# Final norm shared between three engines, plus reordering around the norms: mean matmuls, low-part order, held-back split piece, earlier drain of an SSM block

A Trainium2 kernel in raw Bass, reviewed for correctness before it was run.

## The reference

~~~python
import math
import jax, jax.numpy as jnp
from jax import lax
import numpy as np
D_MODEL = 2048
BATCH = 1
SEQ = 256
DEPTH = 2
N_MIXERS = 2
N_ATTN_LAYERS = (DEPTH + 1) // 2
N_SSM_LAYERS = DEPTH // 2
N_HEADS = 16
HEAD_DIM = D_MODEL // N_HEADS
DILATED_GROUPS = ((128, 1), (512, 4), (2048, 16))
N_DGROUPS = len(DILATED_GROUPS)
ATTN_BLOCK = 128
QK_COLS = N_DGROUPS * N_HEADS * HEAD_DIM
V_COLS = N_HEADS * HEAD_DIM
ATTN_IN_COLS = 2 * QK_COLS + V_COLS
SSM_GROUP = 16
SSM_NGROUPS = D_MODEL // SSM_GROUP
SSM_STATE = 64
STEP_MIN = 0.001
STEP_MAX = 0.1
D_FF = 5632
CONV_W = 3
EPS = 1e-6
kernel_name = "hybrid_dilated_attn_s5_convffn_adaln"
def rms_norm(x, g):
    xf = x.astype(jnp.float32)
    y = xf * lax.rsqrt(jnp.mean(xf * xf, axis=-1, keepdims=True) + EPS)
    return (y * g.astype(jnp.float32)).astype(x.dtype)
def alibi_slopes():
    return 2.0 ** (-8.0 * jnp.arange(1, N_HEADS + 1, dtype=jnp.float32) / N_HEADS)
def dilated_branch(q, k, v, window, dilation):
    B, T, H, dh = q.shape
    blk = ATTN_BLOCK
    span = window // dilation
    L = -(-T // dilation)
    nb = -(-L // blk)
    Lp = nb * blk
    Tp = Lp * dilation
    def to_classes(a):
        a = jnp.pad(a, ((0, 0), (0, Tp - T), (0, 0), (0, 0)))
        a = a.reshape(B, Lp, dilation, H, dh).transpose(0, 2, 1, 3, 4)
        return a.reshape(B, dilation, nb, blk, H, dh)
    def with_prev(a):
        prev = jnp.pad(a, ((0, 0), (0, 0), (1, 0), (0, 0), (0, 0), (0, 0)))[:, :, :-1]
        return jnp.concatenate([prev, a], axis=3)
    qb = to_classes(q)
    kk = with_prev(to_classes(k))
    vv = with_prev(to_classes(v))
    s = jnp.einsum('brnqhc,brnkhc->brnhqk', qb, kk,
                   preferred_element_type=jnp.float32) * (HEAD_DIM ** -0.5)
    qi = jnp.arange(blk)[:, None]
    kj = jnp.arange(2 * blk)[None, :]
    dist = blk + qi - kj
    nidx = jnp.arange(nb)[:, None, None]
    valid = (dist >= 0) & (dist <= span) & (nidx * blk + kj - blk >= 0)
    bias = -alibi_slopes()[:, None, None] * (dist * dilation).astype(jnp.float32)
    s = jnp.where(valid[:, None], s + bias, -jnp.inf)
    m = jnp.max(s, axis=-1, keepdims=True)
    e = jnp.exp(s - m)
    den = jnp.sum(e, axis=-1, keepdims=True)
    lse = (m + jnp.log(den))[..., 0]
    p = e / den
    o = jnp.einsum('brnhqk,brnkhc->brnqhc', p, vv.astype(jnp.float32))
    o = o.reshape(B, dilation, Lp, H, dh).transpose(0, 2, 1, 3, 4).reshape(B, Tp, H, dh)[:, :T]
    lse = lse.transpose(0, 1, 2, 4, 3).reshape(B, dilation, Lp, H).transpose(0, 2, 1, 3)
    lse = lse.reshape(B, Tp, H)[:, :T]
    return o, lse
def dilated_attention(h, w_in, w_out):
    B, T, _ = h.shape
    proj = h @ w_in
    q, k, v = jnp.split(proj, [QK_COLS, 2 * QK_COLS], axis=-1)
    q = q.reshape(B, T, N_DGROUPS, N_HEADS, HEAD_DIM)
    k = k.reshape(B, T, N_DGROUPS, N_HEADS, HEAD_DIM)
    v = v.reshape(B, T, N_HEADS, HEAD_DIM)
    outs, lses = [], []
    for g, (window, dilation) in enumerate(DILATED_GROUPS):
        o, l = dilated_branch(q[:, :, g], k[:, :, g], v, window, dilation)
        outs.append(o)
        lses.append(l)
    wts = jax.nn.softmax(jnp.stack(lses, axis=0), axis=0)
    o = sum(wts[g][..., None] * outs[g] for g in range(N_DGROUPS))
    return o.reshape(B, T, V_COLS).astype(h.dtype) @ w_out
def _ssm_combine(left, right):
    a1r, a1i, b1r, b1i = left
    a2r, a2i, b2r, b2i = right
    return (a2r * a1r - a2i * a1i,
            a2r * a1i + a2i * a1r,
            a2r * b1r - a2i * b1i + b2r,
            a2r * b1i + a2i * b1r + b2i)
def _s5_core(ug, lb_re, lb_im, bb_re, bb_im, c_re, c_im):
    T = ug.shape[0]
    bu_re = jnp.einsum('tgc,gpc->tgp', ug, bb_re)
    bu_im = jnp.einsum('tgc,gpc->tgp', ug, bb_im)
    ar = jnp.broadcast_to(lb_re, (T,) + lb_re.shape)
    ai = jnp.broadcast_to(lb_im, (T,) + lb_im.shape)
    _, _, xr, xi = lax.associative_scan(_ssm_combine, (ar, ai, bu_re, bu_im), axis=0)
    return jnp.einsum('tgp,gcp->tgc', xr, c_re) - jnp.einsum('tgp,gcp->tgc', xi, c_im)
def s5_mixer(h, w_in, log_step, a_re, a_im, b_re, b_im, c_re, c_im, d_skip, w_gate, w_out):
    B, T, _ = h.shape
    f32 = jnp.float32
    u = (h @ w_in).astype(f32)
    ug = u.reshape(B, T, SSM_NGROUPS, SSM_GROUP)
    step = jnp.exp(log_step.astype(f32))[:, None]
    lr, li = a_re.astype(f32), a_im.astype(f32)
    mag = jnp.exp(lr * step)
    ang = li * step
    lb_re = mag * jnp.cos(ang)
    lb_im = mag * jnp.sin(ang)
    nr, ni = lb_re - 1.0, lb_im
    den = lr * lr + li * li
    coef_re = ((nr * lr + ni * li) / den)[..., None]
    coef_im = ((ni * lr - nr * li) / den)[..., None]
    br, bi = b_re.astype(f32), b_im.astype(f32)
    bb_re = coef_re * br - coef_im * bi
    bb_im = coef_re * bi + coef_im * br
    cr, ci = c_re.astype(f32), c_im.astype(f32)
    y = lax.map(lambda us: _s5_core(us, lb_re, lb_im, bb_re, bb_im, cr, ci), ug)
    y = y.reshape(B, T, D_MODEL) + d_skip.astype(f32) * u
    g = jax.nn.gelu(y).astype(h.dtype)
    g = g * jax.nn.sigmoid(g @ w_gate)
    return g @ w_out
def conv_ffn(h, w_up, conv_w, conv_b, w_down):
    T = h.shape[1]
    a = h @ w_up
    ap = jnp.pad(a, ((0, 0), (CONV_W - 1, 0), (0, 0)))
    a = conv_b + sum(conv_w[j] * ap[:, j:j + T] for j in range(CONV_W))
    gate, up = jnp.split(a, 2, axis=-1)
    return (jax.nn.silu(gate) * up) @ w_down
def setup_inputs(seed: int = 0) -> dict:
    key = jax.random.key(seed)
    ks = iter(jax.random.split(key, 32))
    f32 = jnp.float32
    def nrm(shape, std):
        return std * jax.random.normal(next(ks), shape, f32)
    D, F, G, P, C = D_MODEL, D_FF, SSM_NGROUPS, SSM_STATE, SSM_GROUP
    NA, NB = N_ATTN_LAYERS, N_SSM_LAYERS
    x = nrm((BATCH, SEQ, D), 1.0)
    c = nrm((BATCH, D), 1.0)
    ada_w = nrm((DEPTH, D, 6 * D), 0.3 * D ** -0.5)
    ada_b = nrm((DEPTH, 6 * D), 0.01)
    norm1_g = 1.0 + nrm((DEPTH, D), 0.05)
    norm2_g = 1.0 + nrm((DEPTH, D), 0.05)
    attn_w_in = nrm((NA, D, ATTN_IN_COLS), D ** -0.5)
    attn_w_out = nrm((NA, V_COLS, D), V_COLS ** -0.5)
    ssm_w_in = nrm((NB, D, D), D ** -0.5)
    ssm_log_step = jax.random.uniform(next(ks), (NB, G), f32,
                                      minval=math.log(STEP_MIN), maxval=math.log(STEP_MAX))
    ssm_a_re = -0.5 * jnp.exp(nrm((NB, G, P), 0.05))
    ssm_a_im = jnp.pi * jnp.arange(P, dtype=f32) + nrm((NB, G, P), 0.01)
    ssm_b_re = nrm((NB, G, P, C), (2.0 * C) ** -0.5)
    ssm_b_im = nrm((NB, G, P, C), (2.0 * C) ** -0.5)
    ssm_c_re = nrm((NB, G, C, P), P ** -0.5)
    ssm_c_im = nrm((NB, G, C, P), P ** -0.5)
    ssm_d = nrm((NB, D), 0.5)
    ssm_w_gate = nrm((NB, D, D), D ** -0.5)
    ssm_w_out = nrm((NB, D, D), D ** -0.5)
    ffn_w_up = nrm((DEPTH, D, 2 * F), D ** -0.5)
    ffn_conv_w = nrm((DEPTH, CONV_W, 2 * F), CONV_W ** -0.5)
    ffn_conv_b = nrm((DEPTH, 2 * F), 0.01)
    ffn_w_down = nrm((DEPTH, F, D), F ** -0.5)
    final_norm_g = 1.0 + nrm((D,), 0.05)
    return {"x": x, "c": c, "ada_w": ada_w, "ada_b": ada_b,
            "norm1_g": norm1_g, "norm2_g": norm2_g,
            "attn_w_in": attn_w_in, "attn_w_out": attn_w_out,
            "ssm_w_in": ssm_w_in, "ssm_log_step": ssm_log_step,
            "ssm_a_re": ssm_a_re, "ssm_a_im": ssm_a_im,
            "ssm_b_re": ssm_b_re, "ssm_b_im": ssm_b_im,
            "ssm_c_re": ssm_c_re, "ssm_c_im": ssm_c_im,
            "ssm_d": ssm_d, "ssm_w_gate": ssm_w_gate, "ssm_w_out": ssm_w_out,
            "ffn_w_up": ffn_w_up, "ffn_conv_w": ffn_conv_w, "ffn_conv_b": ffn_conv_b,
            "ffn_w_down": ffn_w_down, "final_norm_g": final_norm_g}
def reference(x, c, ada_w, ada_b, norm1_g, norm2_g, attn_w_in, attn_w_out,
              ssm_w_in, ssm_log_step, ssm_a_re, ssm_a_im, ssm_b_re, ssm_b_im,
              ssm_c_re, ssm_c_im, ssm_d, ssm_w_gate, ssm_w_out,
              ffn_w_up, ffn_conv_w, ffn_conv_b, ffn_w_down, final_norm_g):
    cs = jax.nn.silu(c)
    for i in range(DEPTH):
        j = i // N_MIXERS
        mod = (cs @ ada_w[i] + ada_b[i])[:, None, :]
        sh1, sc1, g1, sh2, sc2, g2 = jnp.split(mod, 6, axis=-1)
        h = rms_norm(x, norm1_g[i]) * (1.0 + sc1) + sh1
        if i % N_MIXERS == 0:
            mix = dilated_attention(h, attn_w_in[j], attn_w_out[j])
        else:
            mix = s5_mixer(h, ssm_w_in[j], ssm_log_step[j], ssm_a_re[j], ssm_a_im[j],
                           ssm_b_re[j], ssm_b_im[j], ssm_c_re[j], ssm_c_im[j],
                           ssm_d[j], ssm_w_gate[j], ssm_w_out[j])
        x = x + g1 * mix
        h = rms_norm(x, norm2_g[i]) * (1.0 + sc2) + sh2
        x = x + g2 * conv_ffn(h, ffn_w_up[i], ffn_conv_w[i], ffn_conv_b[i], ffn_w_down[i])
    return rms_norm(x, final_norm_g)
_drawn_inputs = setup_inputs
def setup_inputs(seed=0):
    import zlib
    import numpy as np
    out = dict(_drawn_inputs(seed))
    spreads = {}
    factors = {'ada_b': 5.044,
     'norm1_g': 8.0,
     'norm2_g': 4.524,
     'ssm_log_step': 64.0,
     'ssm_a_re': 64.0,
     'ssm_a_im': 64.0,
     'ssm_b_re': 64.0,
     'ssm_b_im': 64.0,
     'ssm_c_re': 64.0,
     'ssm_c_im': 64.0,
     'ssm_w_gate': 8.0,
     'ffn_conv_b': 8.0}
    for name, (base, spread) in spreads.items():
        noise = np.random.default_rng([zlib.crc32(name.encode()), seed]).standard_normal(out[name].shape)
        drawn = base * np.exp(spread * noise) if base else spread * noise
        out[name] = __import__('jax').numpy.asarray(drawn.astype(out[name].dtype))
    for name, factor in factors.items():
        out[name] = (out[name] * factor).astype(out[name].dtype)
    return out
~~~

## The kernel before

This version passed the check below.

Parts that the change does not touch are left out, as marked.

~~~python
import functools
import math
from contextlib import ExitStack
import numpy as np
import concourse.bass as bass
from concourse import mybir
F32 = mybir.dt.float32
F32R = mybir.dt.float32r
I32 = mybir.dt.int32
ALU = mybir.AluOpType
ACT = mybir.ActivationFunctionType
AX = mybir.AxisListType
P = 128
D = 2048
T = 256
KT = D // P
HEADS = 16
GROUPS = ((128, 1), (512, 4), (2048, 16))
NG = len(GROUPS)
SCALE = P ** -0.5
F = 5632
FB = F // P
HALF = FB // 2
EPS = 1e-6
SG, SC, SP_ = 128, 16, 64
TILES = SG * SP_ // P
NEG = -1e30
PIECE = 8
HI_FIRST, LO_FIRST = 4, 4
LAG = 4
RAW = 8
S5_RAW = 4
MODW = 1024
FIRST_PARTS = (0, 2, 1, 3)
ROW_FROM = 5
EARLY, EARLY_STEPS = 9, 21
HELD = ("qkv0", "qkv1")
MODB = MODW // P
ADA = 4
WIDE = {"qkv", "ssm_out", "up1a", "up1a_end", "down1a", "up1b", "up1b_end",
        "down1b"}
CHUNK = 4
NCH = T // CHUNK
class Stream:
    def __init__(self, name, base, blocks_before, slots, uses, count, pieces, ring, tight, ada, sum_due, take_due,
                 crossed):
# ... lines 47 to 62 left out
    def number(self, i, j):
        return self.base + i * self.length + j
    def block(self, i, b):
        return self.block0 + i * self.blocks + b
    def landed(self, i, j):
# ... lines 68 to 149 left out
def build(nc, a, out):
    st = plan()
    ctx = ExitStack()
    with ctx:
        def sb(name, shape, dt=F32):
            return ctx.enter_context(nc.sbuf_tensor(name, [P, *shape], dt))
        def bank(name, shape):
            return ctx.enter_context(nc.psum_tensor(name, [P, *shape], F32))
        def sem(name):
            return ctx.enter_context(nc.semaphore(name))
        with nc.sbuf_tensor("before", [P, 2 * HALF * T + 2 * KT * T], F32) as before:
# ... lines 161 to 219 left out
        acc_spare = raw[:, RAW - 1, :]
        t16a, _ = cut(raw_flat, (RAW - 1) * MODW, TILES, SC)
        t16b, _ = cut(raw_flat, (RAW - 2) * MODW, TILES, SC)
        early = [cut(h_flat, (KT + 4 * n) * T, MODW)[0] for n in range(4)]
        early += [cut(a_flat, 0, MODW)[0]] + [ada[:, n, :] for n in range(ADA)]
        partial = [cut(work, o, T)[0] for o in (3584, 3840, 4096, 4352, 4608, 4864, 3072, 5120, 5376, 2048, 2304, 2560,
                                                2816, 5632)]
        partial += [cut(held[:, :], b * T, T)[0] for b in range(14)]
        hf, o = cut(work, 0, 8, T)
        normed, _ = cut(work, 0, KT, T)
        qk, o = cut(work, 0, 2, 6, T)
        v_t, o = cut(work, o, T)
        v_sb, o = cut(work, o, 2, P)
        rel, o = cut(work, o, NG, T)
        s0, o = cut(work, o, NG, P)
        s1, o = cut(work, o, NG, T)
        p_t, o = cut(work, o, 3 * P)
        taps, o = cut(work, 2048, FB, 2, 3)
        tap_b, o = cut(work, o, FB, 2)
# ... lines 239 to 296 left out
        cs_d = nc.dram_tensor("cs_d", [2 * MODW], F32, kind="Internal").ap()
        ef_d = nc.dram_tensor("ef_d", [KT, P, 256], F32, kind="Internal").ap()
        cw_d = nc.dram_tensor("cw_d", [KT, P, 4 * 2 * SC], F32, kind="Internal").ap()
        lam_d = nc.dram_tensor("lam_d", [2, KT, CHUNK * 512], F32, kind="Internal").ap()
        lamr_d = nc.dram_tensor("lamr_d", [KT, 2, SC, CHUNK * 512], F32, kind="Internal").ap()
        tab_d = nc.dram_tensor("tab_d", [KT, P, 512], F32, kind="Internal").ap()
        cp_d = nc.dram_tensor("cp_d", [KT, P, 640], F32, kind="Internal").ap()
        bp_d = nc.dram_tensor("bp_d", [KT, P, 512], F32, kind="Internal").ap()
        u_d = nc.dram_tensor("u_d", [KT, P * T], F32, kind="Internal").ap()
# ... lines 306 to 347 left out
            sem("u_out"), sem("e_done"), sem("kb_done"), sem("kd_made"), sem("cw_clear"), sem("cw_made"), sem("mag_made"))
        turned_in, zin_made, scanned, turned_out, x_made, y_done = (
            sem("turned_in"), sem("zin_made"), sem("scanned"), sem("turned_out"), sem("x_made"), sem("y_done"))
        ypre_done, gelu_done, g_hi, g_lo = (
            sem("ypre_done"), sem("gelu_done"), sem("g_hi"), sem("g_lo"))
        conv2, tail_added = sem("conv2"), sem("tail_added")
        q_tail, up_tail = sem("q_tail"), sem("up_tail")
        gf_ready, gm_ready, gg_hi, gg_lo = (
            sem("gf_ready"), sem("gm_ready"), sem("gg_hi"), sem("gg_lo"))
        out_ready, out_done = sem("out_ready"), sem("out_done")
        UPS = {"up0a": 0, "up0a_end": 18, "up0b": 22, "up0b_end": 40,
               "up1a": 44, "up1a_end": 54, "up1b": 66, "up1b_end": 86}
        first_wide_pair = min([UPS[n] for n in UPS if n in WIDE])
        def tails_before(name):
            n = 0
            for s in st.values():
                if s.name == name:
                    return n
                if s.wide and not s.name.startswith(("up", "qkv")):
# ... lines 367 to 385 left out
        def _(sp):
            sp.dma_start(cs[:], a["c"]).then_inc(c_in, 16)
            def early_piece(e):
                slot, _, behind = early_place(e)
                wait(sp, early_added, behind)
                if slot >= 5:
                    sp.wait_ge(ada_summed, 2 * KT)
                sp.dma_start(early[slot], a["ada_w"][FIRST_PARTS[2 + e // KT], e % KT]).then_inc(early_in[slot], 16)
            def first_weights(j):
                s = st["qkv0"]
                sp.wait_ge(ada_summed, 21 + j)
                blk, k0, nk, _ = s.pieces[j]
                sp.dma_start(raw[:, j % s.ring, 0:nk * P], a["w_in"][blk // 7, blk % 7][:, k0 * P:(k0 + nk) * P]).then_inc(
                    raw_in[j % s.ring], 16)
            for n in range(2 * KT):
# ... lines 401 to 410 left out
            def weights(name, src, done=0):
                s = st[name]
                def load(i, j):
                    blk, k0, nk, _ = s.pieces[j]
                    n = s.number(i, j)
                    if name == "qkv0" and j < s.ring:
                        sp.wait_ge(ada_summed, 2 * KT)
                        wait(sp, prep_done, j // 6)
                    ahead = s.tight if isinstance(i, int) and i == 0 and j < s.ring else s.ring
                    wait(sp, lo_ready, n - ahead + 1)
                    sp.dma_start(raw[:, j % s.ring, 0:nk * P], src(i, blk)[:, k0 * P:(k0 + nk) * P]).then_inc(
                        raw_in[j % s.ring], 16)
                    if s.ada:
                        part0 = s.ada[0]
                        for late_by, k in s.parts_at(i, j):
                            if name == "qkv1" and k == 0:
                                sp.wait_ge(early_added, 2 * KT)
                            part = ada_part_done(name) + i + late_by
                            if s.name == "gate" and k == 0:
                                sp.wait_ge(ypre_done, KT)
                            wait(sp, ada_used, KT * (part - 4) + k - ADA + 1)
                            source = a["ada_w"][4, k] if name == "qkv1" or late_by and name == "qkv" else (
                                a["ada_t"][i + part0 + late_by - ROW_FROM, k])
                            sp.dma_start(ada[:, k % ADA, :], source).then_inc(ada_in[k % ADA], 16)
                    if name == "qkv0":
                        for e in early_at(j):
# ... lines 437 to 449 left out
            weights("qkv0", lambda i, b: a["w_in"][b // 7, b % 7], done=2)
            weights("qkv1", lambda i, b: a["w_in"][b // 7, b % 7])
            weights("qkv", lambda i, b: a["w_in"][2 * i + 4 + b // 7, b % 7])
            weights("attn_out", lambda i, b: a["w_out"][b])
            ffn(0)
            weights("ssm_in", lambda i, b: a["ssm_w_in"][b])
            weights("gate", lambda i, b: a["ssm_w_gate"][b])
            weights("ssm_out", lambda i, b: a["ssm_w_out"][b])
            ffn(1)
            for q in range(4):
                sp.wait_ge(out_ready, 4 * q + 4)
                sp.dma_start(out[:, 4 * q:4 * q + 4, :], normed[:, 4 * q:4 * q + 4, :]).then_inc(out_done, 16)
            sp.wait_ge(out_done, 64)
        @block.scalar
        def _(act):
            act.dma_start(prep[:, 0:3, :], a["ssm_p"]).then_inc(prep_in, 16)
            act.dma_start(cs_first[0:1], a["c_row"]).then_inc(c_row_in, 16)
            act.wait_ge(c_in, 16)
            act.wait_ge(ones_ready, 1)
            nc.scalar.activation(cs[:], cs[:], ACT.Silu).then_inc(cs_ready, 1)
            act.wait_ge(c_row_in, 16)
            nc.scalar.activation(cs_first[0:1], cs_first[0:1], ACT.Silu).then_inc(row_made, 1)
# ... lines 472 to 476 left out
            act.wait_ge(row_made, 1)
            act.dma_start(cs_d.unsqueeze(0), cs_first[0:1]).then_inc(row_stored, 16)
            act.wait_ge(x_in, 16)
            for k in range(KT):
                nc.scalar.activation(squares[:, k, :], x[:, k, :], ACT.Square).then_inc(first_sq, 1)
            act.wait_ge(consts_in, 16 * 10)
            def high(s):
                def f(i, j):
# ... lines 485 to 487 left out
                    nc.scalar.activation(w_hi[:, j % LAG, 0:nk * P], raw[:, j % s.ring, 0:nk * P],
                                         ACT.Copy).then_inc(hi_ready, 1)
                return f
            def split_first(name, over):
# ... lines 492 to 498 left out
            def take_root(number):
                nc.scalar.activation(primer[:], ones[:, 0:1], ACT.Sqrt)
                act.wait_ge(norm_link, 1)
                nc.scalar.activation(root, meansq, ACT.Sqrt).then_inc(root_ready, 1)
            def norm(number, layer, shift, k0=0, nk=KT, following=None):
                for k in range(k0, k0 + nk):
                    if following and k == 11:
# ... lines 506 to 624 left out
            def plain(name, carry=None, keep=False):
# ... lines 626 to 674 left out
                        return f
                    def store_bp(n):
                        def f(i):
                            act.wait_ge(bp_made, n + 1)
                            act.dma_start(bp_d[n], bp_o[:, n % 2].rearrange("p a b c -> p (a b c)")).then_inc(bp_out[n % 2], 16)
                        return f
                    for n in range(KT):
                        late.setdefault(3 * n, []).append(load_b(n))
                        late.setdefault(3 * n + 5, []).append(store_bp(n))
                return run_steps(act, s.count, s.length, high(s), late, carry=carry, keep=keep)
            def up(name, layer, carry):
                s = st[name]
                pair0 = UPS[name]
                f0 = pair0 - 44 * layer
                def tail(pl, side):
                    def f(i):
                        pair = pair0 + i * (s.blocks // 2) + pl
                        block_ready(s, i, 2 * pl + side)
                        wait(act, conv2, 2 * (pair - first_wide_pair) + side - 1)
                        nc.scalar.activation(whole[:, side, :], proj[side][:, T:2 * T], ACT.Copy).then_inc(up_tail, 1)
                    return f
                def tap2(pl, side):
                    def f(i):
                        pair = pair0 + i * (s.blocks // 2) + pl
                        fb = f0 + i * (s.blocks // 2) + pl
                        if s.wide:
                            act.wait_ge(block_out, s.block(i, 2 * pl + side) + 1)
                        else:
                            block_ready(s, i, 2 * pl + side)
                        wait(act, gated_ready, pair - 1)
                        nc.scalar.activation(conv[:, pl % 2, side, :], whole[:, side, :] if s.wide else proj[side][:, 0:T],
                                             ACT.Identity,
                                             bias=tap_b[:, fb, side:side + 1],
                                             scale=taps[:, fb, side, 2:3]).then_inc(conv0, 1)
                        if side == 1:
                            if s.wide:
                                act.wait_ge(conv2, 2 * (pair - first_wide_pair) + 1)
                            else:
                                act.wait_ge(block_out, s.block(i, 2 * pl) + 1)
                            nc.scalar.activation(silu[:, pl % 2, :], conv[:, pl % 2, 0, :], ACT.Silu).then_inc(silu_ready, 1)
                    return f
                def act_high(pl):
                    def f(i):
                        pair = pair0 + i * (s.blocks // 2) + pl
                        dst = pair0 % HALF + i * (s.blocks // 2) + pl
                        act.wait_ge(gated_ready, pair + 1)
                        nc.scalar.activation(a_hi[:, dst, :], gated[:, pl % 2, :], ACT.Copy).then_inc(act_hi, 1)
                    return f
                late = {}
# ... lines 724 to 773 left out
            late = {}
            def take_u(n):
                def f(i):
                    block_ready(s5, i, n)
                    wait(act, ypre_done, n - 3)
                    nc.scalar.activation(u[:, n % 4], proj[n % 2][:, 0:T].rearrange("p (a j) -> p j a", j=CHUNK),
                                         ACT.Copy).then_inc(block_out, 1)
                    act.wait_ge(block_out, s5.block(i, n) + 1)
                    act.dma_start(u_d[n].rearrange("(p f) -> p f", p=P), u[:, n % 4].rearrange("p a b -> p (a b)")
                                  ).then_inc(u_out, 16)
# ... lines 784 to 802 left out
            def gelu(n):
                def f(i):
                    act.wait_ge(ypre_done, n + 1)
                    wait(act, g_lo, n - 1)
                    nc.scalar.activation(geluo[:, n % 2, :], ypre[:, n % 2, :], ACT.Gelu_apprx_tanh).then_inc(gelu_done, 1)
                    act.wait_ge(gelu_done, n + 1)
                    nc.scalar.activation(a_hi[:, n, :], geluo[:, n % 2, :], ACT.Copy).then_inc(g_hi, 1)
                return f
            def ahead(load, n):
                return lambda i: load(n)
            for n in range(KT):
                late.setdefault(2 * n + (4 if n == KT - 1 else 5), []).append(take_u(n))
                late.setdefault(2 * n + 6, []).append(turn_u(n))
                late.setdefault(2 * n + 9, []).append(widen_c(n))
                if n + 2 < KT:
                    late.setdefault(2 * n + 9, []).append(ahead(load_bp, n + 2))
                    late.setdefault(2 * n + 10, []).append(ahead(load_cp, n + 2))
                    late.setdefault(2 * n + 10, []).append(ahead(load_tab, n + 2))
                late.setdefault(2 * n + 13, []).append(gelu(n))
            carry = run_steps(act, s.count, s.length, high(s), late, done=HI_FIRST + 1, keep=True)
            s = st["gate"]
            late = {}
            def gate(b):
                def f(i):
                    n = i * s.blocks + b
                    block_ready(s, i, b)
                    wait(act, gm_ready, n - 1)
                    nc.scalar.activation(sig[:, b % 2, :], home(s, b), ACT.Sigmoid).then_inc(block_out, 1)
                return f
            def gate_high(b):
                def f(i):
                    n = i * s.blocks + b
                    act.wait_ge(gm_ready, n + 1)
                    nc.scalar.activation(h_hi[:, n, :], gmul[:, b % 2, :], ACT.Copy).then_inc(gg_hi, 1)
                return f
            for b in range(s.blocks):
                late.setdefault(s.end_of[b] + 4, []).append(gate(b))
                late.setdefault(s.end_of[b] + 6, []).append(gate_high(b))
            carry = run_steps(act, s.count, s.length, high(s), late, carry=moved(carry, {4: 3, 5: 3, 7: 4, 9: 5, 11: 5}),
                              keep=True)
            load_taps(1)
            split_first("up1a", plain("ssm_out", sooner(carry, 4), keep=True))
            norm(3, 1, 3 * KT, following="up1a")
            ffn(1)
        @block.vector
        def _(dve):
            V = nc.vector
            links = [0]
            def link(ins):
                links[0] += 1
                ins.then_inc(prep_link, 1)
                dve.wait_ge(prep_link, links[0])
            def exp_small(dst, src, k, r, q):
                magic = 12582912.0
# ... lines 857 to 892 left out
            def take_early(n):
                part = FIRST_PARTS[2 + n]
                cols = slice(part * MODB, (part + 1) * MODB)
                dve.wait_ge(early_summed, 2)
                V.tensor_tensor(mod[:, 0, cols], early_ps[n], mod_b[:, 0, cols], ALU.add).then_inc(mod_ready, 1)
            def inverse_root(number):
                dve.wait_ge(mean_ready, number + 1)
                V.tensor_scalar(meansq, mean_ps, EPS, None, ALU.add).then_inc(norm_link, 1)
                if number:
                    return
# ... lines 903 to 912 left out
            def tile_full(number, k):
                V.scalar_tensor_tensor(out=hf[:, k % 8, :], in0=x[:, k, :], scalar=hscale[:, k:k + 1], in1=rstd_ps,
                                       op0=ALU.mult, op1=ALU.mult).then_inc(norm_full, 1)
            def tile_low(number, mod_layer, shift, k):
                dve.wait_ge(norm_hi, KT * number + k + 1)
                V.scalar_tensor_tensor(out=h_lo[:, k, :], in0=hf[:, k % 8, :],
                                       scalar=mod[:, mod_layer, shift + k:shift + k + 1],
                                       in1=h_hi[:, k, :].bitcast(F32), op0=ALU.add, op1=ALU.subtract).then_inc(norm_lo, 1)
            def tiles(number, mod_layer, shift, k0, nk):
                dve.wait_ge(rstd_out, number + 1)
                for k in range(k0, k0 + nk):
                    if k >= 8:
                        dve.wait_ge(norm_lo, KT * number + k - 7)
                    tile_full(number, k)
                    if k >= k0 + 2:
                        tile_low(number, mod_layer, shift, k - 2)
                tile_low(number, mod_layer, shift, k0 + nk - 2)
                tile_low(number, mod_layer, shift, k0 + nk - 1)
            def take_first(q):
                part = FIRST_PARTS[q]
                cols = slice(part * MODB, (part + 1) * MODB)
                dve.wait_ge(ada_summed, KT * (q + 1))
                V.tensor_tensor(diag, first_ps[q], lane[:].unsqueeze(1).broadcast_to([P, MODB, 32]), ALU.mult
                                ).then_inc(first_link, 1)
                dve.wait_ge(first_link, 2 * q + 1)
                V.tensor_reduce(mod[:, 0, cols], diag, AX.X, ALU.add).then_inc(first_link, 1)
                dve.wait_ge(first_link, 2 * q + 2)
                V.tensor_tensor(mod[:, 0, cols], mod[:, 0, cols], mod_b[:, 0, cols], ALU.add).then_inc(mod_ready, 1)
            def first_scale(half):
                ks = slice(half * KT // 2, (half + 1) * KT // 2)
                dve.wait_ge(mod_ready, 2 * half + 2)
                V.scalar_tensor_tensor(out=hscale[:, ks], in0=mod[:, 0, KT:2 * KT][:, ks], scalar=1.0,
                                       in1=gains[:, 0, ks], op0=ALU.add, op1=ALU.mult).then_inc(scale_made, 1)
                dve.wait_ge(scale_made, half + 1)
            def take_mod(part, done):
                cols = slice(part * MODB, (part + 1) * MODB) if isinstance(part, int) else bass.ds(part * MODB, MODB)
# ... lines 949 to 956 left out
                V.tensor_tensor(mod_all[:, cols], mod_b_all[:, cols], sums[:, :, 1], ALU.add).then_inc(mod_ready, 1)
            def low(s):
                def f(i, j):
                    _, _, nk, _ = s.pieces[j]
                    dve.wait_ge(hi_ready, s.number(i, j) + 1)
                    V.tensor_tensor(w_lo[:, j % LAG, 0:nk * P], raw[:, j % s.ring, 0:nk * P],
                                    w_hi[:, j % LAG, 0:nk * P].bitcast(F32), ALU.subtract).then_inc(lo_ready, 1)
                    if s.ada:
                        part = ada_part_done(s.name) + i
# ... lines 966 to 977 left out
                return f
            def split_first(name, over):
                for j in range(LO_FIRST - 1):
                    low(st[name])(0, j)
                    for f in over.pop(j, ()):
                        f()
                for due in sorted(over):
                    for f in over[due]:
                        f()
                low(st[name])(0, LO_FIRST - 1)
            def take_parts(s, late):
                if s.own_part:
                    part0 = s.ada[0]
                    before = ada_part_done(s.name)
                    late.setdefault(s.take_due, []).append(
                        lambda i: take_mod(part0 + i, before + i + 1))
            dve.wait_ge(prep_in, 16)
            R = lambda k: prep[:, k, :]
            lr, li, ls, step, m1, m2, m3, cos, sin, cre, cim, m4, ncre, ncim = (R(k) for k in range(14))
# ... lines 997 to 1067 left out
            dve.wait_ge(first_sq, KT)
            V.tensor_reduce(sumsq[:], squares.rearrange("p k t -> p t k"), AX.X, ALU.add).then_inc(first_sum, 1)
            dve.wait_ge(first_sum, 1)
            dve.wait_ge(consts_in, 16 * 10)
            V.tensor_copy(hscale[:], gains[:, 0, :]).then_inc(coef_made, 1)
            take_first(0)
            inverse_root(0)
# ... lines 1075 to 1085 left out
                take_early(0)
                take_early(1)
                first_scale(1)
                dve.wait_ge(norm_lo, 8)
                for k in range(8, KT):
                    tile_full(0, k)
            def second_low(i):
                for k in range(8, KT):
                    tile_low(0, 0, 0, k)
            def norm(number, mod_layer, shift, after):
                wait(dve, mod_ready, after)
                if shift is None:
                    V.tensor_copy(hscale[:], gains[:, number, :]).then_inc(scale_made, 1)
                else:
                    V.scalar_tensor_tensor(out=hscale[:], in0=mod[:, mod_layer, shift + KT:shift + 2 * KT], scalar=1.0,
                                           in1=gains[:, number, :], op0=ALU.add, op1=ALU.mult).then_inc(scale_made, 1)
                inverse_root(number)
                dve.wait_ge(scale_made, number + 2)
                if shift is not None:
                    tiles(number, mod_layer, shift, 0, KT)
                    return
                dve.wait_ge(rstd_out, number + 1)
                for k in range(KT):
                    V.scalar_tensor_tensor(out=normed[:, k, :], in0=x[:, k, :], scalar=hscale[:, k:k + 1], in1=rstd_ps,
                                           op0=ALU.mult, op1=ALU.mult).then_inc(out_ready, 1)
            def join(b):
                def f(i):
                    head, m = divmod(b, 7)
                    if m == 6:
                        wait(dve, v_turned, head)
                    else:
                        wait(dve, scores_done, head - 1)
                    dve.wait_ge(block_out, 28 + b)
                    dve.wait_ge(piece_done, 28 + b + 1)
                    V.tensor_tensor(v_t if m == 6 else qk[:, head % 2, m, :], proj[b % 2][:, 0:T], partial[b], ALU.add
                                    ).then_inc(block_out, 1)
                return f
            def gather(s, i0, hl, m):
                def f(i):
                    b = 7 * hl + m
                    dst = v_t if m == 6 else qk[:, hl, m, :]
                    dve.wait_ge(q_tail, 14 * (i + i0 - 2) + b + 1)
                    V.tensor_tensor(dst, proj[b % 2][:, 0:T], dst, ALU.add).then_inc(block_out, 1)
                return f
            def softmax(i0, hl):
# ... lines 1131 to 1278 left out
            def up(name, layer, carry):
# ... lines 1280 to 1290 left out
                def taps10(pl, side):
                    def f(i):
# ... lines 1293 to 1304 left out
                        if side == 1:
                            if s.wide:
                                dve.wait_ge(conv2, 2 * (pair - first_wide_pair) + 2)
                            else:
                                dve.wait_ge(block_out, s.block(i, 2 * pl + 1) + 1)
                            dve.wait_ge(silu_ready, pair + 1)
                            wait(dve, act_lo, pair - 1)
# ... lines 1312 to 1325 left out
                    carry = up(f"up{layer}{h}", layer, carry)
                    carry = up(f"up{layer}{h}_end", layer, carry)
                    carry = residual(f"down{layer}{h}", layer, 5 * KT, carry, keep=(h == "a" or layer == 0))
                return carry
            last = [f for due in sorted(over) for f in over[due]]
            key, taken, value, head0_low, scores_in, sums_in, head1_low = last
            split_first("up0a", residual("attn_out", 0, 2 * KT, {0: [key], 1: [taken], 2: [value, head0_low, scores_in], 3: [sums_in],
                                                                4: [head1_low]}, keep=True))
            dve.wait_ge(tab_out[0], 16 * KT // 2)
            norm(1, 0, 3 * KT, 10)
            split_first("ssm_in", ffn(0))
            norm(2, 1, 0, 16)
            s = s5 = st["ssm_in"]
            late = {}
            over_ri = lambda v: v.unsqueeze(1).broadcast_to([P, 2, 4, NCH])
            def spread_k(n):
                def f(i):
                    dve.wait_ge(kb_done, n + 1)
                    wait(dve, y_done, n - 1)
                    V.tensor_tensor(kd[:, n % 2],
                                    k_ps[n % 2].rearrange("p (k o) -> p k o", k=CHUNK).unsqueeze(2).broadcast_to([P, CHUNK, 8, SC]),
# ... lines 1347 to 1395 left out
            def gate(b):
                def f(i):
                    n = i * s.blocks + b
                    dve.wait_ge(block_out, s.block(i, b) + 1)
                    dve.wait_ge(gf_ready, n + 1)
                    wait(dve, gg_lo, n - 1)
                    V.tensor_tensor(gmul[:, b % 2, :], gfull[:, b % 2, :], sig[:, b % 2, :], ALU.mult).then_inc(gm_ready, 1)
                return f
            for b in range(s.blocks):
                late.setdefault(s.end_of[b] + 4, []).append(gate(b))
            take_parts(s, late)
            carry = run_steps(dve, s.count, s.length, low(s), late,
                              carry=moved(carry, {4: 3, 5: 3, 6: 3, 7: 4, 8: 5, 10: 5}), keep=True)
            split_first("up1a", residual("ssm_out", 1, 2 * KT, carry, keep=True))
            norm(3, 1, 3 * KT, 22)
            ffn(1)
            norm(4, 1, None, 24)
        @block.gpsimd
        def _(pool):
            G = nc.gpsimd
            def square_step(k, number):
                n = (KT - 1) * (number - 1) + k
                if isinstance(k, int) and k == 0:
                    wait(pool, mean_ready, number)
                    G.tensor_tensor(sumsq[:], x[:, 0, :], x[:, 0, :], ALU.mult).then_inc(sumsq_made, 1)
                else:
                    pool.wait_ge(sumsq_made, n)
                    G.tensor_tensor(square[:], x[:, k, :], x[:, k, :], ALU.mult).then_inc(sq_made, 1)
                    pool.wait_ge(sq_made, n - number + 1)
                    G.tensor_tensor(sumsq[:], sumsq[:], square[:], ALU.add).then_inc(sumsq_made, 1)
            G.memset(zero[:], 0.0)
            G.memset(exponent[:], -0.5)
            G.memset(ones[:], 1.0).then_inc(ones_ready, 1)
            links = [0]
            def link(ins):
                links[0] += 1
                ins.then_inc(ef_link, 1)
                pool.wait_ge(ef_link, links[0])
            R = lambda k: prep[:, k, :]
            m1, m2, m3, cos, sin, cre, cim, ncre, ncim = (R(k) for k in (4, 5, 6, 7, 8, 9, 10, 12, 13))
            pr, pi = R(0), R(1)
            wide = lambda v, w: v.unsqueeze(2).broadcast_to([P, TILES, w])
            def double(re, im):
# ... lines 1439 to 1442 left out
                link(G.tensor_tensor(pr, m1, m2, ALU.subtract))
            pool.wait_ge(coef_made, 1)
            cr, ci = c_raw[:, :, 0, :], c_raw[:, :, 1, :]
            link(G.tensor_tensor(t16a, cr, wide(ncim, SC), ALU.mult))
# ... lines 1447 to 1541 left out
            def magnitudes(n):
                def f(i):
                    wait(pool, scanned, 2 * (n - 1))
                    G.tensor_tensor(magt[:, n % 2], mag[:, 4 * n:4 * n + 4].unsqueeze(2).broadcast_to([P, 4, NCH]),
                                    not_first[:].unsqueeze(1).broadcast_to([P, 4, NCH]), ALU.mult).then_inc(mag_made, 1)
                return f
            def g_low(n):
                def f(i):
                    pool.wait_ge(g_hi, n + 1)
                    G.tensor_tensor(a_lo[:, n, :], geluo[:, n % 2, :], a_hi[:, n, :].bitcast(F32),
                                    ALU.subtract).then_inc(g_lo, 1)
                return f
            pool.wait_ge(act_lo, FB)
            for q in range(2):
                pool.wait_ge(bp_out[q], 16 * KT // 2)
            G.memset(c_wide, 0.0).then_inc(cw_clear, 1)
            for n in range(KT):
# ... lines 1559 to 1563 left out
            def whole(b):
                def f(i):
                    n = i * s.blocks + b
                    wait(pool, gm_ready, n - 1)
                    G.tensor_tensor(gfull[:, b % 2, :], a_hi[:, n, :].bitcast(F32), a_lo[:, n, :].bitcast(F32),
                                    ALU.add).then_inc(gf_ready, 1)
                return f
            def gate_low(b):
                def f(i):
                    n = i * s.blocks + b
                    pool.wait_ge(gg_hi, n + 1)
                    G.tensor_tensor(h_lo[:, n, :], gmul[:, b % 2, :], h_hi[:, n, :].bitcast(F32),
                                    ALU.subtract).then_inc(gg_lo, 1)
                return f
            for b in range(s.blocks):
                late.setdefault(s.end_of[b] + 3, []).append(whole(b))
                late.setdefault(s.end_of[b] + 6, []).append(gate_low(b))
            carry = run_steps(pool, s.count, s.length, lambda i, j: None, late, carry=sooner(carry, 2), keep=True)
            residual("ssm_out", 3, carry)
            take_root(3)
            ffn(1, 4)
            take_root(4)
        @block.tensor
        def _(pe):
            mm = nc.tensor.matmul
            def products(s, hi, lo, ready, cross=False):
                def piece(i, j, signals, cut_at=None, rest=False):
                    b, k0, nk, last = s.pieces[j]
                    n = s.number(i, j)
                    held = s.name in HELD
                    first = isinstance(i, int) and i == 0 and b == 0
                    if k0 == 0 or held:
                        wait(pe, block_out, s.block(i, b) - (1, 2, 2, 3, 2, 1)[min(b, 5) if s.crossed else 0])
                    pe.wait_ge(lo_ready, n + 1)
                    o = home(s, b)
# ... lines 1599 to 1650 left out
                                 start=True, stop=True)
                ins.then_inc(mod_summed, 1)
            def sum_parts(s, late):
                if s.name == "qkv1":
                    def f(i):
                        pe.wait_ge(v_ready, 4)
                        sum_part(acc_spare, 4, (ada_used, KT))
                    late.setdefault(s.sum_due, []).append(f)
            def mean(number):
                if number:
                    pe.wait_ge(sumsq_made, (KT - 1) * number)
                    pe.wait_ge(last_squared, number)
                else:
                    pe.wait_ge(first_sum, 1)
                for b in range(2):
                    ins = mm(mean_ps[:, b:b + 1], sumsq[:, b * P:(b + 1) * P], mean_w[:, 0:1], start=True, stop=not number)
                    if number:
                        ins = mm(mean_ps[:, b:b + 1], last_square[:, b * P:(b + 1) * P], mean_w[:, 0:1], start=False,
                                 stop=True)
                ins.then_inc(mean_ready, 1)
            def spread_root(number):
                if number:
                    pe.wait_ge(root_ready, number + 1)
                else:
                    pe.wait_ge(norm_link, 5)
                for b in range(2):
                    ins = mm(rstd_ps[:, b * P:(b + 1) * P], rstd[:, b:b + 1].broadcast_to([P, P]), ident[:],
                             start=True, stop=True)
                ins.then_inc(rstd_out, 1)
            def norm(number):
                mean(number)
                spread_root(number)
# ... lines 1683 to 1848 left out
_OUT = (P, KT, T)
def kernel(**inputs):
# ... lines 1851 to 1856 left out
    L = v["ada_w"].shape[0]
# ... lines 1858 to 1900 left out
    arrays["slopes"] = np.tile(slope.astype(np.float32), (P, 1))
    p = np.arange(P)
    arrays["own"] = (p[:, None] // SC == np.arange(8)[None, :]).astype(np.float32)
    arrays["not_first"] = np.tile((np.arange(NCH) > 0).astype(np.float32), (P, 1))
# ... lines 1905 to 1909 left out
    for name, m in arrays.items():
        maps["in_" + name] = m = np.ascontiguousarray(m)
        aps[name] = nc.dram_tensor("in_" + name, m.shape, F32, kind="ExternalInput").ap()
    out = nc.dram_tensor("out", _OUT, F32, kind="ExternalOutput").ap()
# ... lines 1914 to 1917 left out
~~~

## The change

The change shortens the stretches around each RMS norm where engines wait on one another. The last norm's gain is applied to x on ScalarE while the last down projection is still running. VectorE then multiplies twelve tiles by the inverse root and GpSimd the other four, using a copy of the root in SBUF, and two queues store the output. At the inner norms, the mean matmuls over `sumsq` start before the last square is ready, the fourth low piece fills the wait for the root, and each low tile follows its full tile more closely. In the SSM input projection, block 1 leaves PSUM at step 5 rather than step 7.

~~~diff
--- before.py
+++ after.py
@@ -33,8 +33,9 @@
 MODW = 1024
 FIRST_PARTS = (0, 2, 1, 3)
 ROW_FROM = 5
 EARLY, EARLY_STEPS = 9, 21
+BY_DVE = 12
 HELD = ("qkv0", "qkv1")
 MODB = MODW // P
 ADA = 4
 WIDE = {"qkv", "ssm_out", "up1a", "up1a_end", "down1a", "up1b", "up1b_end",
@@ -225,9 +226,11 @@
         partial = [cut(work, o, T)[0] for o in (3584, 3840, 4096, 4352, 4608, 4864, 3072, 5120, 5376, 2048, 2304, 2560,
                                                 2816, 5632)]
         partial += [cut(held[:, :], b * T, T)[0] for b in range(14)]
         hf, o = cut(work, 0, 8, T)
-        normed, _ = cut(work, 0, KT, T)
+        normed, o = cut(work, 0, KT, T)
+        rstd_all, _ = cut(work, o, T)
+        xg, _ = cut(h_flat, 0, KT, T)
         qk, o = cut(work, 0, 2, 6, T)
         v_t, o = cut(work, o, T)
         v_sb, o = cut(work, o, 2, P)
         rel, o = cut(work, o, NG, T)
@@ -353,9 +356,10 @@
         conv2, tail_added = sem("conv2"), sem("tail_added")
         q_tail, up_tail = sem("q_tail"), sem("up_tail")
         gf_ready, gm_ready, gg_hi, gg_lo = (
             sem("gf_ready"), sem("gm_ready"), sem("gg_hi"), sem("gg_lo"))
-        out_ready, out_done = sem("out_ready"), sem("out_done")
+        xg_made, rstd_copied = sem("xg_made"), sem("rstd_copied")
+        out_ready, out_rest, out_done = sem("out_ready"), sem("out_rest"), sem("out_done")
         UPS = {"up0a": 0, "up0a_end": 18, "up0b": 22, "up0b_end": 40,
                "up1a": 44, "up1a_end": 54, "up1b": 66, "up1b_end": 86}
         first_wide_pair = min([UPS[n] for n in UPS if n in WIDE])
         def tails_before(name):
@@ -455,12 +459,12 @@
             weights("ssm_in", lambda i, b: a["ssm_w_in"][b])
             weights("gate", lambda i, b: a["ssm_w_gate"][b])
             weights("ssm_out", lambda i, b: a["ssm_w_out"][b])
             ffn(1)
-            for q in range(4):
-                sp.wait_ge(out_ready, 4 * q + 4)
-                sp.dma_start(out[:, 4 * q:4 * q + 4, :], normed[:, 4 * q:4 * q + 4, :]).then_inc(out_done, 16)
-            sp.wait_ge(out_done, 64)
+            for k in range(0, BY_DVE, 4):
+                sp.wait_ge(out_ready, k + 4)
+                sp.dma_start(out[:, k:k + 4, :], normed[:, k:k + 4, :]).then_inc(out_done, 16)
+            sp.wait_ge(out_done, 16 * (BY_DVE // 4 + (KT - BY_DVE) // 2))
         @block.scalar
         def _(act):
             act.dma_start(prep[:, 0:3, :], a["ssm_p"]).then_inc(prep_in, 16)
             act.dma_start(cs_first[0:1], a["c_row"]).then_inc(c_row_in, 16)
@@ -680,8 +684,18 @@
                         return f
                     for n in range(KT):
                         late.setdefault(3 * n, []).append(load_b(n))
                         late.setdefault(3 * n + 5, []).append(store_bp(n))
+                if name == "down1b":
+                    def weigh(b):
+                        def f(i):
+                            k = i * s.blocks + b
+                            act.wait_ge(block_out, s.block(i, b) + 1)
+                            nc.scalar.activation(xg[:, k, :], x[:, k, :], ACT.Copy, scale=gains[:, 4, bass.ds(k, 1)]
+                                                 ).then_inc(xg_made, 1)
+                        return f
+                    for b in range(s.blocks):
+                        late.setdefault(s.end_of[b] + 5, []).append(weigh(b))
                 return run_steps(act, s.count, s.length, high(s), late, carry=carry, keep=keep)
             def up(name, layer, carry):
                 s = st[name]
                 pair0 = UPS[name]
@@ -810,9 +824,9 @@
                 return f
             def ahead(load, n):
                 return lambda i: load(n)
             for n in range(KT):
-                late.setdefault(2 * n + (4 if n == KT - 1 else 5), []).append(take_u(n))
+                late.setdefault(5 if n == 1 else 2 * n + (4 if n == KT - 1 else 5), []).append(take_u(n))
                 late.setdefault(2 * n + 6, []).append(turn_u(n))
                 late.setdefault(2 * n + 9, []).append(widen_c(n))
                 if n + 2 < KT:
                     late.setdefault(2 * n + 9, []).append(ahead(load_bp, n + 2))
@@ -843,8 +857,13 @@
             load_taps(1)
             split_first("up1a", plain("ssm_out", sooner(carry, 4), keep=True))
             norm(3, 1, 3 * KT, following="up1a")
             ffn(1)
+            act.wait_ge(rstd_out, 5)
+            nc.scalar.activation(rstd_all, rstd_ps, ACT.Copy).then_inc(rstd_copied, 1)
+            for n, k in enumerate(range(BY_DVE, KT, 2)):
+                act.wait_ge(out_rest, n + 1)
+                act.dma_start(out[:, k:k + 2, :], normed[:, k:k + 2, :]).then_inc(out_done, 16)
         @block.vector
         def _(dve):
             V = nc.vector
             links = [0]
@@ -923,11 +942,10 @@
                 for k in range(k0, k0 + nk):
                     if k >= 8:
                         dve.wait_ge(norm_lo, KT * number + k - 7)
                     tile_full(number, k)
-                    if k >= k0 + 2:
-                        tile_low(number, mod_layer, shift, k - 2)
-                tile_low(number, mod_layer, shift, k0 + nk - 2)
+                    if k >= k0 + 1:
+                        tile_low(number, mod_layer, shift, k - 1)
                 tile_low(number, mod_layer, shift, k0 + nk - 1)
             def take_first(q):
                 part = FIRST_PARTS[q]
                 cols = slice(part * MODB, (part + 1) * MODB)
@@ -983,9 +1001,8 @@
                         f()
                 for due in sorted(over):
                     for f in over[due]:
                         f()
-                low(st[name])(0, LO_FIRST - 1)
             def take_parts(s, late):
                 if s.own_part:
                     part0 = s.ada[0]
                     before = ada_part_done(s.name)
@@ -1091,24 +1108,23 @@
                     tile_full(0, k)
             def second_low(i):
                 for k in range(8, KT):
                     tile_low(0, 0, 0, k)
-            def norm(number, mod_layer, shift, after):
+            def norm(number, mod_layer, shift, after, following):
                 wait(dve, mod_ready, after)
-                if shift is None:
-                    V.tensor_copy(hscale[:], gains[:, number, :]).then_inc(scale_made, 1)
-                else:
-                    V.scalar_tensor_tensor(out=hscale[:], in0=mod[:, mod_layer, shift + KT:shift + 2 * KT], scalar=1.0,
-                                           in1=gains[:, number, :], op0=ALU.add, op1=ALU.mult).then_inc(scale_made, 1)
+                V.scalar_tensor_tensor(out=hscale[:], in0=mod[:, mod_layer, shift + KT:shift + 2 * KT], scalar=1.0,
+                                       in1=gains[:, number, :], op0=ALU.add, op1=ALU.mult).then_inc(scale_made, 1)
                 inverse_root(number)
+                low(st[following])(0, LO_FIRST - 1)
                 dve.wait_ge(scale_made, number + 2)
-                if shift is not None:
-                    tiles(number, mod_layer, shift, 0, KT)
-                    return
-                dve.wait_ge(rstd_out, number + 1)
-                for k in range(KT):
-                    V.scalar_tensor_tensor(out=normed[:, k, :], in0=x[:, k, :], scalar=hscale[:, k:k + 1], in1=rstd_ps,
-                                           op0=ALU.mult, op1=ALU.mult).then_inc(out_ready, 1)
+                tiles(number, mod_layer, shift, 0, KT)
+            def last_norm():
+                inverse_root(4)
+                dve.wait_ge(xg_made, KT)
+                dve.wait_ge(rstd_out, 5)
+                for k in range(0, BY_DVE, 2):
+                    V.tensor_tensor(normed[:, k:k + 2, :], xg[:, k:k + 2, :], rstd_ps.unsqueeze(1).broadcast_to([P, 2, T]),
+                                    ALU.mult).then_inc(out_ready, 2)
             def join(b):
                 def f(i):
                     head, m = divmod(b, 7)
                     if m == 6:
@@ -1331,11 +1347,11 @@
             key, taken, value, head0_low, scores_in, sums_in, head1_low = last
             split_first("up0a", residual("attn_out", 0, 2 * KT, {0: [key], 1: [taken], 2: [value, head0_low, scores_in], 3: [sums_in],
                                                                 4: [head1_low]}, keep=True))
             dve.wait_ge(tab_out[0], 16 * KT // 2)
-            norm(1, 0, 3 * KT, 10)
+            norm(1, 0, 3 * KT, 10, "up0a")
             split_first("ssm_in", ffn(0))
-            norm(2, 1, 0, 16)
+            norm(2, 1, 0, 16, "ssm_in")
             s = s5 = st["ssm_in"]
             late = {}
             over_ri = lambda v: v.unsqueeze(1).broadcast_to([P, 2, 4, NCH])
             def spread_k(n):
@@ -1406,11 +1422,11 @@
             take_parts(s, late)
             carry = run_steps(dve, s.count, s.length, low(s), late,
                               carry=moved(carry, {4: 3, 5: 3, 6: 3, 7: 4, 8: 5, 10: 5}), keep=True)
             split_first("up1a", residual("ssm_out", 1, 2 * KT, carry, keep=True))
-            norm(3, 1, 3 * KT, 22)
+            norm(3, 1, 3 * KT, 22, "up1a")
             ffn(1)
-            norm(4, 1, None, 24)
+            last_norm()
         @block.gpsimd
         def _(pool):
             G = nc.gpsimd
             def square_step(k, number):
@@ -1582,8 +1598,13 @@
             residual("ssm_out", 3, carry)
             take_root(3)
             ffn(1, 4)
             take_root(4)
+            pool.wait_ge(xg_made, KT)
+            pool.wait_ge(rstd_copied, 1)
+            for k in range(BY_DVE, KT, 2):
+                G.tensor_tensor(normed[:, k:k + 2, :], xg[:, k:k + 2, :], rstd_all.unsqueeze(1).broadcast_to([P, 2, T]),
+                                ALU.mult).then_inc(out_rest, 1)
         @block.tensor
         def _(pe):
             mm = nc.tensor.matmul
             def products(s, hi, lo, ready, cross=False):
@@ -1656,18 +1677,20 @@
                         pe.wait_ge(v_ready, 4)
                         sum_part(acc_spare, 4, (ada_used, KT))
                     late.setdefault(s.sum_due, []).append(f)
             def mean(number):
-                if number:
+                halves = [(mean_ps[:, b:b + 1], slice(b * P, (b + 1) * P)) for b in range(2)]
+                if not number:
+                    pe.wait_ge(first_sum, 1)
+                    for to, tokens in halves:
+                        ins = mm(to, sumsq[:, tokens], mean_w[:, 0:1], start=True, stop=True)
+                else:
                     pe.wait_ge(sumsq_made, (KT - 1) * number)
+                    for b, (to, tokens) in enumerate(halves):
+                        mm(to, sumsq[:, tokens], mean_w[:, 0:1], start=(b == 0), stop=False)
                     pe.wait_ge(last_squared, number)
-                else:
-                    pe.wait_ge(first_sum, 1)
-                for b in range(2):
-                    ins = mm(mean_ps[:, b:b + 1], sumsq[:, b * P:(b + 1) * P], mean_w[:, 0:1], start=True, stop=not number)
-                    if number:
-                        ins = mm(mean_ps[:, b:b + 1], last_square[:, b * P:(b + 1) * P], mean_w[:, 0:1], start=False,
-                                 stop=True)
+                    for b, (to, tokens) in enumerate(halves):
+                        ins = mm(to, last_square[:, tokens], mean_w[:, 0:1], start=False, stop=(b == 1))
                 ins.then_inc(mean_ready, 1)
             def spread_root(number):
                 if number:
                     pe.wait_ge(root_ready, number + 1)
~~~

## The check

The check is the build for the chip, then a run in the instruction-level simulator with its race detector on. The run must end, and the outputs must be finite and agree with the reference within bounds. The ways it can end:

A. it passes
B. a data race: two accesses to the same memory (SBUF, PSUM or DRAM) that nothing orders, a PSUM bank conflict among them
C. a semaphore race: a wait that different increments can meet, or an increment or clear that is not ordered with a wait and can change what the wait sees
D. deadlock or hang: instructions wait on each other for ever, whether the build finds the cycle, the simulator stops, or the run times out
E. NaN or inf turns up in an output or on the way
F. wrong values: finite, but they differ from the reference by more than the check allows
G. a read of memory that was never written or still holds another tile's data, or an access out of bounds
H. the build refuses the kernel: no space, an operand or instruction that the hardware rules do not allow, or a check of the builder such as low-precision accumulation
I. the chip stops the program with an error

## The review, before the run

**Mean matmuls.** `start=(b == 0)` clears the bank's written bits. Half 1 then finds its column's bits clear and overwrites, and both `last_square` matmuls accumulate. Nothing on TensorE comes between them. The earlier read of `mean_ps` precedes the previous `spread_root`, which waited for `root_ready` (or `norm_link`). Safe, provided nothing live on another engine shares the bank.

**Low tiles.** Each k gets one `tile_low`: k-1 inside the loop and the last one after it. `tile_full(8)` reuses slot 0 of `hf` and waits for `norm_lo` to count one tile. Safe.

**Moved piece 3.** The three visible `split_first` callers (up0a, ssm_in, up1a) each get the piece back in `norm`, through `low(st[following])(0, LO_FIRST - 1)`. The `lo_ready` order is unchanged. `mean` needs sums and squares, not that piece, so no cycle appears.

**xg.** It overlays the start of `h_flat`. ScalarE writes tile k only after `block_out` for a down1b block, and TensorE reaches that block after up1b_end's reads of h. Consumers wait `xg_made >= 16`. This relies on the hidden residual raising `block_out` with the x update, and doing so no later than ScalarE's step `end_of + 5`.

**Output counts.** VectorE makes six increments of 2, and SP waits for 4, 8 and 12. GpSimd makes two increments of 1, and ScalarE waits for 1 and 2. `out_done` gets 3 + 2 DMAs, and the wait is 80. That wait is on the total, so DMA order does not matter. `rstd_all` occupies 4096 to 4352 of `work`, beyond `normed`, and is written only after `rstd_out` 5.

**rstd_ps at the end.** ScalarE's copy and VectorE's multiplies both wait for `rstd_out` 5 and then read the same PSUM bank, unordered. The Trainium skill's PSUM page counts even two reads of one bank and quadrant by different engines as a collision. A checker that follows this rule would object, but only at the very end of the run.

**SSM input drain: the least trusted place.** The old schedule on ScalarE was `take_u(n)` at step 2n+5 and `turn_u(n)` at 2n+6. The sequence was take 0 (5), turn 0 (6), take 1 (7), turn 1 (8). At step 34, `turn_u(14)` is appended before `take_u(15)`, so the alternation holds there too.

`take_u` ends with `act.dma_start(u_d[n]...)` and `.then_inc(u_out, 16)`, on the single semaphore `u_out`. The read-back of `u_d[n]` must wait for that store. The body of `turn_u` is not shown, but the natural wait is `u_out >= 16 * (n + 1)`. With alternation only one store is ever outstanding, so the count names one DMA.

The new key `5 if n == 1 else ...` puts `take_u(0)` and `take_u(1)` both at step 5, with turn 0 still at step 6. Inside `take_u(1)`, the waits are for its matmul block, `ypre_done` and its own `block_out`. None covers completion of store 0.

Two stores of 16 are therefore in flight when turn 0 waits for 16. Store 1 alone can reach 16, or 8 + 8 from both can. The DMA page of the Trainium skill says that completions on one issuing queue are not FIFO, and warns against sharing a semaphore between DMAs in flight. `u_d[0]` could then be read before it has landed.

Elsewhere the kernel gives each in-flight slot its own semaphore: `raw_in[j % s.ring]`, `ada_in[k % ADA]`, `bp_out[n % 2]`. `u_out` has no such split. The four slots of `u` protect the SBUF source, not this count. This point also comes before the final norm in the run.

The order of `block_out` is still 0 then 1, and block 1 needs no piece whose high part comes after step 5, so a hang is unlikely.

Chances: A 0.19, B 0.17, C 0.50, D 0.05, E 0.01, F 0.03, G 0.01, H 0.03, I 0.01.

Forecast: C

## The result

The version failed with a semaphore race.

~~~text
SemaphoreRace: Activation (I-5828) waits for semaphore $225 u_out >= 16, which can be met by Activation (I-5819) (incremented it to 16) and also by Activation (I-5823) (incremented it to 32): on hardware the wait may pass after either.
~~~

## Why

**The lines.** The SSM input projection fills its ScalarE schedule with this changed line:

`late.setdefault(5 if n == 1 else 2 * n + (4 if n == KT - 1 else 5), []).append(take_u(n))`

The line after it is unchanged: `late.setdefault(2 * n + 6, []).append(turn_u(n))`.

Each `take_u(n)` ends with `act.dma_start(u_d[n]...)` and `.then_inc(u_out, 16)`. There is one semaphore, `u_out`, for all sixteen stores.

**Order before.** Take 0 came at step 5, turn 0 at 6, take 1 at 7 and turn 1 at 8. Assume that turn n waits for `u_out` to reach 16 * (n + 1). Then only store n was outstanding at that wait, so one increment could meet it. Step 34 keeps the pattern: `turn_u(14)` is appended in trip 14, before `take_u(15)` in trip 15.

**Order after.** For n = 0 the key is 0 + 5 = 5, and for n = 1 it is also 5. `take_u(0)` is appended first and `take_u(1)` second. Turn 0 stays at step 6. Both stores are issued before the first wait.

Between the two stores, `take_u(1)` waits for its block and for its own `block_out`; its count for `ypre_done` is n - 3 = -2, which asks for nothing. None of these shows that store 0 has completed.

**The message.** The increment to 16 is the first on `u_out`, which by this order is `take_u(0)` (I-5819). The increment to 32 is the second, `take_u(1)` (I-5823). The wait for 16 (I-5828) comes later on the same engine, which fits turn 0 at step 6. By the message either store could bring the semaphore to 16, and a mixture of parts of both could too, so the wait does not identify store 0.

The next wait, for 32, comes at step 8 with exactly two stores issued, and take 2 does not come before step 9. By this count only the first wait is ambiguous.

**Repair (none is shown; not run).** The smallest is the old line:

`late.setdefault(2 * n + (4 if n == KT - 1 else 5), []).append(take_u(n))`

It restores the alternation, and with it the meaning of the wait. By this count that cures the race and does not merely silence the check. The earlier version passed with that line.

A repair that keeps block 1 at step 5 would give alternate stores their own semaphores, as `bp_out[n % 2]` does. Each wait would then count the stores of its own parity. It needs edits at every wait on `u_out`, and those are not printed. It is not run either.

The final norm, the mean matmuls, the low-tile order and the moved fourth piece have no part in this message.

**Not settled.** The body of `turn_u` is not printed, so its wait value and the read-back of `u_d[n]` are inferred from the message and the schedule. The report also does not show whether the rest of the change would pass. In particular, ScalarE and VectorE both read `rstd_ps` after `rstd_out` 5 with nothing ordering them, and no run above judges that.

## On a chip

The hazard is there too, though whether it would show in the output is not known: the Trainium skill's DMA page says that DMAs on one issuing queue need not complete in order and that, when two in flight share a semaphore, a wait can pass before the first has fully landed, with stale data seen on trn2. If the step after the wait reads `u_d[0]` back, as the names and the schedule suggest, it could read bytes that store 0 has not yet written. That read is not printed, and no chip run of this kernel is shown.

## The review in hindsight

The review was right. The deciding step was to work out the keys of the changed `late.setdefault` line for n = 0 and n = 1, find both at step 5 with turn 0 still at 6, and then ask which waits inside `take_u(1)` cover store 0. It concluded: "Two stores of 16 are therefore in flight when turn 0 waits for 16." The tool names the same situation, with one wait for 16 and two increments, to 16 and to 32.

It also tested the other odd key, `4 if n == KT - 1`, and found that the alternation holds at step 34. So it did not blame a line that was already there and had passed.

It marked the wait in `turn_u` as inferred ("the natural wait is"), and the reported value of 16 agrees. It set the unordered reads of `rstd_ps` behind this fault because they come at the end of the run. The result neither confirms nor refutes that suspicion.

## What to carry to other kernels

When a step that issues a DMA is moved earlier in a schedule, list the issues and waits on its semaphore in the new order, and count how many DMAs are outstanding at each wait. If a wait's value can be reached by a later DMA's increment, the wait no longer says which data has landed, even when both DMAs go out on one queue. Spare buffer slots do not separate the counts: consider a semaphore for each transfer in flight, or issue and wait in alternation with each wait asking for the full count issued so far, and count again.
